# A change to a kernel

A Trainium2 kernel in Tile. Each change is traced through the code before it is run; then its result is given, and at the end why.

## The inputs

From the reference program:

~~~python
D_MODEL = 2048
BATCH = 1
SEQ = 512
DEPTH = 1
N_MIXERS = 2
GRID_W = 64
N_HEADS = 16
HEAD_DIM = D_MODEL // N_HEADS
WIN_H_MAX = 8
WIN_W = 16
CONV_WIDTH = 31
D_FF = 4 * D_MODEL
N_CONV_LAYERS = (DEPTH + N_MIXERS - 1) // N_MIXERS
N_NA_LAYERS = DEPTH // N_MIXERS
NORM_EPS = 1e-5
kernel_name = "hybrid_conformer_natten_encoder"
_drawn_inputs = setup_inputs
def setup_inputs(seed: int = 0) -> dict:
    key = jax.random.key(seed)
    ks = jax.random.split(key, 24)
    def nrm(k, shape, scale):
        return jax.random.normal(k, shape, jnp.float32) * scale
    d = D_MODEL
    return {
        "x": nrm(ks[0], (BATCH, SEQ, d), 1.0),
        "norm_mix_g": 1.0 + nrm(ks[1], (DEPTH, d), 0.02),
        "norm_ffn_g": 1.0 + nrm(ks[2], (DEPTH, d), 0.02),
        "final_norm_g": 1.0 + nrm(ks[3], (d,), 0.02),
        "conv_w_pw1": nrm(ks[4], (N_CONV_LAYERS, d, 2 * d), d ** -0.5),
        "conv_b_pw1": nrm(ks[5], (N_CONV_LAYERS, 2 * d), 0.02),
        "conv_w_dw": nrm(ks[6], (N_CONV_LAYERS, CONV_WIDTH, d), CONV_WIDTH ** -0.5),
        "conv_b_dw": nrm(ks[7], (N_CONV_LAYERS, d), 0.02),
        "conv_ln_g": 1.0 + nrm(ks[8], (N_CONV_LAYERS, d), 0.02),
        "conv_ln_b": nrm(ks[9], (N_CONV_LAYERS, d), 0.02),
        "conv_w_pw2": nrm(ks[10], (N_CONV_LAYERS, d, d), d ** -0.5),
        "conv_b_pw2": nrm(ks[11], (N_CONV_LAYERS, d), 0.02),
        "na_w_qkv": nrm(ks[12], (N_NA_LAYERS, d, 3 * d), d ** -0.5),
        "na_b_qkv": nrm(ks[13], (N_NA_LAYERS, 3 * d), 0.02),
        "na_rpb": nrm(ks[14], (N_NA_LAYERS, N_HEADS, 2 * WIN_H_MAX - 1, 2 * WIN_W - 1), 0.1),
        "na_w_o": nrm(ks[15], (N_NA_LAYERS, d, d), d ** -0.5),
        "na_b_o": nrm(ks[16], (N_NA_LAYERS, d), 0.02),
        "ffn_w_up": nrm(ks[17], (DEPTH, d, D_FF), d ** -0.5),
        "ffn_w_down": nrm(ks[18], (DEPTH, D_FF, d), D_FF ** -0.5),
    }
def setup_inputs(seed=0):
    import zlib
    import numpy as np
    out = dict(_drawn_inputs(seed))
    spreads = {}
    factors = {'norm_mix_g': 4.394,
     'norm_ffn_g': 3.32,
     'final_norm_g': 8.683,
     'conv_b_pw1': 4.394,
     'conv_ln_g': 4.199,
     'conv_ln_b': 4.88,
     'conv_b_pw2': 3.203,
     'conv_b_dw': 7.13}
    for name, (base, spread) in spreads.items():
        noise = np.random.default_rng([zlib.crc32(name.encode()), seed]).standard_normal(out[name].shape)
        drawn = base * np.exp(spread * noise) if base else spread * noise
        out[name] = __import__('jax').numpy.asarray(drawn.astype(out[name].dtype))
    for name, factor in factors.items():
        out[name] = (out[name] * factor).astype(out[name].dtype)
    return out
~~~

## The kernel

This version passes the check below.

~~~python
from contextlib import ExitStack
import concourse.bass as bass
import concourse.tile as tile
from concourse import mybir
from concourse.masks import make_identity
from concourse._compat import with_exitstack
F32 = mybir.dt.float32
F32R = mybir.dt.float32r
AF = mybir.ActivationFunctionType
ALU = mybir.AluOpType
PSUM = bass.MemoryType.PSUM
P = 128
T = 512
D = 2048
DFF = 8192
NK = D // P
CW = 31
HALF = CW // 2
UW = T + CW - 1
EPS = 1e-5
C_GMIX, C_GFFN, C_GFIN, C_BA, C_BG, C_BDW, C_LNG, C_LNB, C_BPW2 = (16 * i for i in range(9))
HT = T // 2
EDGE = HT + 16
WBUFS = 3
FORM_AT = {(0, 2): 6, (1, 0): 7}
FIRST_UNITS = [(u, p) for u in range(2) for p in range(3)] + [(0, 3), (1, 3)]
POOL_TAPS = [5, 5, 6, 5] * 3 + [6, 5, 9]
LAST_POOL, LAST_PE = (7, 7), (7, 12)
PE_TAPS = max(LAST_PE)
SHIFT_FROM = 2
WARM = 8
FIRST_POOL = 8
SUM_AT, SCALE_AT = (0, 15), (1, 13)
PE_AT = 4
SPLIT_AT = (1, 4)
NEXT_AT = 7
LN_AT = ((0, 1, 0), (0, 2, 0), (0, 2, 3))
LN_FIRST = (3, 6)
UNIT = 256
N_UNITS = DFF // UNIT
FIN_POOL = (4, 8), ()
@with_exitstack
def conformer_layer(ctx: ExitStack, tc: tile.TileContext, xT, vecs, wdw, w1, w2, wupb, wdn, outT):
    nc = tc.nc
    const = ctx.enter_context(tc.tile_pool(name="const", bufs=1))
    acts = ctx.enter_context(tc.tile_pool(name="acts", bufs=1))
    wpool = ctx.enter_context(tc.tile_pool(name="wpool", bufs=WBUFS))
    pp = ctx.enter_context(tc.tile_pool(name="pp", bufs=1, space=PSUM))
    ctx.enter_context(tc.manual_schedule(engines={mybir.EngineType.PE}))
    vec = const.tile([P, 144], F32, name="vec")
    ones = const.tile([P, P], F32, name="ones")
    nc.vector.memset(ones, 1.0)
    ident = const.tile([P, P], F32, name="ident")
    make_identity(nc, ident)
    tiny = const.tile([P, 1], F32, name="tiny")
    nc.scalar.activation(out=tiny, in_=ones[:, 0:1], func=AF.Sigmoid)
    invd = const.tile([P, 2], F32, name="invd")
    nc.vector.memset(invd[:, 0:1], 1.0 / D)
    nc.vector.memset(invd[:, 1:2], -1.0 / D)
    nmean = const.tile([P, P], F32, name="nmean")
    nc.vector.memset(nmean, -1.0 / P)
    mhalf = const.tile([P, 4], F32, name="mhalf")
    nc.vector.memset(mhalf, -0.5)
    slots = [acts.tile([P, 7, T], F32R, name=f"slot{i}") for i in range(5)]
    def hl(k):
        return tuple(slots[n // 7][:, n % 7, :] for n in (2 * k, 2 * k + 1))
    def col(base, k):
        return vec[:, base + k : base + k + 1]
    pieces = []
    w1v = w1.rearrange("(k p) (s c) -> p s k c", p=P, s=2)
    for k in range(0, NK, 2):
        pieces.append((w1v[:, :, k : k + 2, 0 : 2 * P], [P, 2, 2, 2 * P]))
    for j in range(2, NK):
        for k in range(0, NK, 4):
            pieces.append((w1v[:, :, k : k + 4, j * P : (j + 1) * P], [P, 2, 4, P]))
    n_p1 = len(pieces)
    def wide(w, r0, c0):
        pieces.append((w[r0 : r0 + 2 * P, c0 : c0 + 512].rearrange("(k p) c -> p k c", p=P), [P, 2, 512]))
    for g in range(4):
        for k in range(0, NK, 2):
            wide(w2, k * P, g * 512)
    BLOCKS = [P, 2, 4, P]
    piece_of = {}
    def up_piece(u, p):
        piece_of[u, p] = len(pieces)
        pieces.append((wupb[u, p], BLOCKS))
    def down_pieces(units):
        for g in range(4):
            for u in units:
                wide(wdn, u * UNIT, g * 512)
    jobs = [("up", FIRST_UNITS)]
    for u in range(2, N_UNITS):
        jobs.append(("up", [(u, p) for p in range(4)]))
        if u % 2 == 0 and 2 <= u < N_UNITS - 2:
            jobs.append(("down", (u - 2, u - 1)))
    jobs.append(("down", tuple(range(N_UNITS - 4, N_UNITS))))
    for kind, what in jobs:
        if kind == "up":
            for u, p in what:
                up_piece(u, p)
        else:
            down_pieces(what)
    raws, prepped = {}, {}
    state = {"raw": 0, "prep": 0}
    def fetch(upto):
        while state["raw"] < min(upto, len(pieces)):
            i = state["raw"]
            src, shape = pieces[i]
            r = wtile(i, "wr", F32)
            if i < n_p1:
                for s in range(2):
                    nc.sync.dma_start(out=r[:, s], in_=src[:, s])
            elif shape is BLOCKS:
                nc.sync.dma_start(out=r.rearrange("p a b c -> p (a b c)"), in_=src)
            else:
                nc.sync.dma_start(out=r, in_=src)
            raws[i] = r
            state["raw"] += 1
    def home(i, tag):
        if i == n_p1 and tag != "wr":
            return ph1, tag, 1
        if (i < n_p1 and i % 4 == 3) or i == n_p1 + 4:
            return ph1, tag + "4", 1
        return wpool, tag, WBUFS
    def wtile(i, tag, dtype, shape=None):
        pool, tag, bufs = home(i, tag)
        return pool.tile(shape or pieces[i][1], dtype, tag=tag, name=f"{tag}{i}", bufs=bufs)
    def split_hi(i):
        r = raws[i]
        if i == len(pieces) - 1:
            prepped[i] = slots[1][:, 0:2], slots[1][:, 2:4]
        else:
            prepped[i] = wtile(i, "wh", F32R), wtile(i, "wl", F32R)
        nc.scalar.copy(out=prepped[i][0], in_=r)
    def split_lo(i, eng):
        r = raws.pop(i)
        hi, lo = prepped[i]
        eng.tensor_tensor(out=lo, in0=r, in1=hi.bitcast(F32), op=ALU.subtract)
    def split_blocks(i):
        r = raws.pop(i)
        s = wpool.tile(BLOCKS, F32, tag="ws", name=f"ws{i}", bufs=2)
        hr, hs = (wpool.tile([P, 2, n, P], F32R, tag="wh", name=f"wh{i}_{n}", bufs=WBUFS) for n in (3, 4))
        lr, ls = (wpool.tile([P, 2, n, P], F32R, tag="wl", name=f"wl{i}_{n}", bufs=WBUFS) for n in (3, 4))
        prepped[i] = (hr, lr), (hs, ls)
        nc.scalar.copy(out=hr, in_=r[:, :, 1:4])
        nc.vector.tensor_tensor(
            out=s[:, :, 0:2], in0=r[:, :, 1:3], in1=r[:, :, 0:1].to_broadcast([P, 2, 2, P]), op=ALU.add
        )
        nc.vector.tensor_add(out=s[:, :, 2], in0=s[:, :, 0], in1=r[:, :, 2])
        nc.vector.tensor_add(out=s[:, :, 3], in0=s[:, :, 2], in1=r[:, :, 3])
        nc.vector.tensor_tensor(out=lr, in0=r[:, :, 1:4], in1=hr.bitcast(F32), op=ALU.subtract)
        nc.scalar.copy(out=hs, in_=s)
        nc.vector.tensor_tensor(out=ls, in0=s, in1=hs.bitcast(F32), op=ALU.subtract)
    def prep(upto):
        fetch(upto + 2)
        while state["prep"] < min(upto, len(pieces)):
            i = state["prep"]
            state["prep"] += 1
            if pieces[i][1] is BLOCKS:
                split_blocks(i)
                continue
            split_hi(i)
            split_lo(i, nc.gpsimd if FIRST_POOL <= i < n_p1 else nc.vector)
    def mm3(out, wh, wl, xh, xl, start, stop, **kw):
        nc.tensor.matmul(out, lhsT=wh, rhs=xh, start=start, stop=False, **kw)
        nc.tensor.matmul(out, lhsT=wh, rhs=xl, start=False, stop=False, **kw)
        nc.tensor.matmul(out, lhsT=wl, rhs=xh, start=False, stop=stop, **kw)
    banks_of = {"mm": 4, "x": 3, "y": 1}
    def bank(tag, name):
        return pp.tile([P, T], F32, tag=tag, name=name, bufs=banks_of[tag])
    def diag(r, name, pool):
        n = r.shape[1]
        tag, bufs = ("diag", 2) if pool is ph1 else ("z", 3)
        dg = pool.tile([P, 4, P], F32, tag=tag, name=f"dg_{name}", bufs=bufs)[:, 0:n]
        nc.vector.tensor_tensor(
            out=dg,
            in0=ident[:, None, :].to_broadcast([P, n, P]),
            in1=r[:, :, None].to_broadcast([P, n, P]),
            op=ALU.mult,
        )
        return dg
    def spread(dg, out, start=True):
        nc.tensor.matmul(
            out, lhsT=ones, rhs=dg.rearrange("p a b -> p (a b)"), start=start, stop=True, skip_group_check=True
        )
        return out
    def colsum(b, c0, parts, t0, n, first, last, neg=0):
        for i, part in enumerate(parts):
            for t in range(n):
                nc.tensor.matmul(
                    b[:, c0 + t : c0 + t + 1],
                    lhsT=part[:, t0 + t * P : t0 + (t + 1) * P],
                    rhs=invd[:, neg : neg + 1],
                    start=first and i == 0 and t == 0,
                    stop=last and i == len(parts) - 1,
                    skip_group_check=True,
                )
    def rms_scale(b, name, pool, n=4):
        ms = pool.tile([P, n], F32, tag=f"ms{n}", name=f"ms_{name}", bufs=2)
        nc.vector.tensor_scalar_add(out=ms, in0=b[:, 0:n], scalar1=EPS)
        r = pool.tile([P, n], F32, tag=f"rr{n}", name=f"rr_{name}", bufs=2)
        nc.gpsimd.tensor_tensor(out=r, in0=ms, in1=mhalf[:, 0:n], op=ALU.pow)
        return diag(r, name, pool)
    p1 = ExitStack()
    ph1 = p1.enter_context(tc.tile_pool(name="ph1", bufs=2, reuse_waits="tile"))
    warm = bank("y", "warm")
    for _ in range(WARM):
        nc.tensor.matmul(warm[:, 0:P], lhsT=ones, rhs=ones, start=True, stop=True)
    xg = [ph1.tile([P, 4, T], F32, tag=f"v{g}", name=f"x{g}", bufs=1) for g in range(4)]
    def load_x(k, n=1):
        nc.sync.dma_start(
            out=xg[k // 4][:, k % 4 : k % 4 + n, :],
            in_=xT[k * P : (k + n) * P].rearrange("(k p) t -> p k t", p=P),
        )
    nc.scalar.dma_start(out=vec, in_=vecs)
    for i in range(8):
        raws[i] = wtile(i, "wr", F32)
        prepped[i] = wtile(i, "wh", F32R), wtile(i, "wl", F32R)
        if i < 2:
            for kk in range(2):
                load_x(2 * i + kk)
                nc.sync.dma_start(out=raws[i][:, :, kk], in_=pieces[i][0][:, :, kk])
        else:
            for s in range(2):
                nc.sync.dma_start(out=raws[i][:, s], in_=pieces[i][0][:, s])
            load_x(2 * i, 2)
    state["raw"] = state["prep"] = 8
    wd = ph1.tile([P, NK, CW], F32, name="wd", bufs=1)
    nc.sync.dma_start(out=wd, in_=wdw)
    ubuf = [ph1.tile([P, UW], F32, tag=f"u{i}", name=f"u{i}", bufs=1) for i in range(3)]
    for u in ubuf:
        nc.gpsimd.memset(u[:, 0:HALF], 0.0)
        nc.gpsimd.memset(u[:, HALF + T : UW], 0.0)
    def x_of(k):
        return xg[k // 4][:, k % 4, :]
    def split_scaled(k, src, g):
        hi, lo = hl(k)
        nc.scalar.activation(out=hi, in_=src, func=AF.Copy, scale=g)
        nc.vector.scalar_tensor_tensor(
            out=lo, in0=src, scalar=g, in1=hi.bitcast(F32), op0=ALU.mult, op1=ALU.subtract
        )
        return hi, lo
    ah, al = [None] * NK, [None] * NK
    ssp = bank("x", "ssx")
    ss = ph1.tile([P, T], F32, tag="S", name="ss", bufs=1)
    sqx = {}
    def square_x(k):
        sqx[k] = ph1.tile([P, T], F32, tag=("sq", "vt")[len(sqx) % 2], name=f"sqx{k}")
        nc.scalar.activation(out=sqx[k], in_=x_of(k), func=AF.Square)
    def add_x(k):
        if k == 0:
            nc.vector.tensor_copy(out=ssp, in_=sqx[k])
        else:
            nc.vector.tensor_add(out=ss if k == NK - 1 else ssp, in0=sqx[k], in1=ssp)
    ordered = {mybir.EngineType.DVE, mybir.EngineType.Activation, mybir.EngineType.Pool}
    with tc.manual_schedule(engines=ordered):
        for k in range(NK):
            ah[k], al[k] = split_scaled(k, x_of(k), col(C_GMIX, k))
            i, kk = divmod(k, 2)
            if i < 2 or kk == 0:
                part = slice(kk, kk + 1 + (i > 1))
                r, (hi, lo) = raws[i][:, :, part], prepped[i]
                nc.scalar.copy(out=hi[:, :, part], in_=r)
                nc.vector.tensor_tensor(
                    out=lo[:, :, part], in0=r, in1=hi[:, :, part].bitcast(F32), op=ALU.subtract
                )
            square_x(k)
            if k:
                add_x(k - 1)
        add_x(NK - 1)
    for i in range(8):
        raws.pop(i)
    def pw1(j, t0=0, n=T, more=False, hooks=None):
        pa, pg = bank("mm", f"pa{j}_{t0}")[:, 0:n], bank("mm", f"pg{j}_{t0}")[:, 0:n]
        for k in range(0, NK, 4):
            i = 4 * j + k // 4
            prep(min(i + 4, n_p1))
            wh, wl = prepped[i] if more else prepped.pop(i)
            for kk in range(4):
                if hooks and k + kk in hooks:
                    hooks[k + kk]()
                xh, xl = ah[k + kk][:, t0 : t0 + n], al[k + kk][:, t0 : t0 + n]
                for s, b in ((0, pa), (1, pg)):
                    mm3(b, wh[:, s, kk], wl[:, s, kk], xh, xl, k + kk == 0, k + kk == NK - 1)
        return pa, pg
    def first_pairs(hooks):
        banks = [[bank("mm", f"p{a}{j}") for a in "ag"] for j in range(2)]
        steps = [(j, k) for k in range(12) for j in range(2)] + [(j, k) for j in range(2) for k in range(12, NK)]
        for j, k in steps:
            if k % 4 == 0 and k >= 4:
                prep(8 + k // 4 - (1 - j if k < 12 else 0))
            if (j, k) in hooks:
                hooks[j, k]()
            wh, wl = prepped[k // 2]
            c = slice(j * P, (j + 1) * P)
            for w, x, stop in ((wh, ah[k], False), (wh, al[k], False), (wl, ah[k], k == NK - 1)):
                for s in range(2):
                    nc.tensor.matmul(
                        banks[j][s], lhsT=w[:, s, k % 2, c], rhs=x, start=k == 0 and x is ah[k] and w is wh, stop=stop
                    )
        for i in range(8):
            prepped.pop(i)
        return banks
    vg = [None] * 4
    box = {}
    def glu(j, pa, pg, t0=0):
        n = pa.shape[1]
        r = box["rmix"][:, t0 : t0 + n]
        tg = ph1.tile([P, T], F32, tag="tg", name=f"tg{j}_{t0}", bufs=1)[:, 0:n]
        nc.vector.tensor_mul(out=tg, in0=pg, in1=r)
        nc.scalar.activation(out=tg, in_=tg, func=AF.Sigmoid, bias=col(C_BG, j))
        nc.vector.tensor_mul(out=pa, in0=pa, in1=r)
        nc.vector.scalar_tensor_tensor(
            out=ubuf[j % 3][:, HALF + t0 : HALF + t0 + n],
            in0=pa,
            scalar=col(C_BA, j),
            in1=tg,
            op0=ALU.add,
            op1=ALU.mult,
        )
    def conv_parts(j, npool, t0=0, n=T, npe=0):
        u = ubuf[j % 3][:, t0 : t0 + n + CW - 1]
        vt = ph1.tile([P, T], F32, tag="vt", name=f"vt{j}_{t0}")[:, 0:n]
        if t0 == 0:
            box["chain"] = [bank("x", f"acc{j}_{i}") for i in range(2)]
        chain = [b[:, t0 : t0 + n] for b in box["chain"]]
        end = CW - npe
        pc = []
        def on_pool(c):
            pm = ph1.tile([P, T], F32, tag="pm", name=f"pm{j}_{t0}_{c}", bufs=3)[:, 0:n]
            if c == 0:
                nc.scalar.activation(
                    out=pm, in_=u[:, 0:n], func=AF.Identity, scale=wd[:, j, 0:1], bias=col(C_BDW, j)
                )
                pc.append(pm)
                return
            nc.scalar.activation(out=pm, in_=u[:, c : c + n], func=AF.Copy, scale=wd[:, j, c : c + 1])
            pn = ph1.tile([P, T], F32, tag="pc", name=f"pc{j}_{t0}_{c}")[:, 0:n]
            nc.gpsimd.tensor_add(out=pn, in0=pc[-1], in1=pm)
            pc.append(pn)
        def on_vector(c):
            acc = chain[(c - npool) % 2]
            src = acc
            if c == npool and j >= SHIFT_FROM:
                src = box["kbs"] if t0 else box["kb"][:, 0:n]
            elif c < npool + 2:
                w = wd[:, j, c : c + 1]
                if n == T:
                    nc.scalar.activation(out=acc, in_=u[:, c : c + n], func=AF.Copy, scale=w)
                else:
                    nc.vector.tensor_scalar_mul(out=acc, in0=u[:, c : c + n], scalar1=w)
                return
            nc.vector.scalar_tensor_tensor(
                out=acc if c < end - 1 else vt,
                in0=u[:, c : c + n],
                scalar=wd[:, j, c : c + 1],
                in1=src,
                op0=ALU.mult,
                op1=ALU.add,
            )
        def join():
            nc.vector.tensor_add(out=vt, in0=vt, in1=chain[(end - npool) % 2])
        return on_pool, on_vector, join, vt, pc
    def conv(j, npool):
        on_pool, on_vector, join, vt, pc = conv_parts(j, npool)
        for c in range(npool):
            on_pool(c)
        on_vector(npool + 1)
        for c in (npool, *range(npool + 2, CW)):
            on_vector(c)
        join()
        if j % 4 == 0:
            vg[j // 4] = ph1.tile([P, 4, T], F32, tag=f"v{j // 4}", name=f"v{j // 4}", bufs=1)
        nc.gpsimd.tensor_add(out=vg[j // 4][:, j % 4], in0=vt, in1=pc[-1])
    def conv_pe(acce, t0, n, i0, i1, npe, start=True):
        u = ubuf[(NK - 1) % 3]
        for i in range(i0, i1):
            c = CW - 1 - i
            nc.tensor.matmul(
                acce[:, t0 : t0 + n],
                lhsT=box["dgw"][:, i],
                rhs=u[:, t0 + c : t0 + c + n],
                start=start and i == 0,
                stop=i == npe - 1,
                skip_group_check=True,
            )
    def shift():
        box["kb"] = bank("y", "kb")
        nc.tensor.matmul(box["kb"], lhsT=nmean, rhs=vg[0][:, 0, :], start=True, stop=True)
        box["kbs"] = ph1.tile([P, HT], F32, name="kbs", bufs=1)
        nc.scalar.copy(out=box["kbs"], in_=box["kb"][:, HT:T])
    def sums(j):
        v = vg[j // 4][:, j % 4, :]
        if j < SHIFT_FROM:
            nc.vector.tensor_add(out=v, in0=v, in1=box["kb"])
        sq = ph1.tile([P, T], F32, tag="sq", name=f"sq{j}")
        nc.scalar.activation(out=sq, in_=v, func=AF.Square)
        box[j] = (v, sq)
        if j == NK - 2:
            return
        if j == 0:
            box["S"] = ph1.tile([P, T], F32, tag="S", name="S", bufs=1)
            box["Q"] = ph1.tile([P, T], F32, tag="Q", name="Q", bufs=1)
            nc.gpsimd.tensor_copy(out=box["S"], in_=v)
            nc.gpsimd.tensor_copy(out=box["Q"], in_=sq)
        else:
            nc.gpsimd.tensor_add(out=box["S"], in0=box["S"], in1=v)
            nc.gpsimd.tensor_add(out=box["Q"], in0=box["Q"], in1=sq)
    def x_sum():
        with tc.high_priority():
            b = bank("x", "cs_mix")
            colsum(b, 0, [ss], 0, 4, True, True)
            box["dg"] = rms_scale(b, "mix", ph1)
    def x_scale():
        with tc.high_priority():
            box["rmix"] = ph1.tile([P, T], F32, name="rmix", bufs=1)
            nc.scalar.copy(out=box["rmix"], in_=spread(box["dg"], bank("x", "sp_mix")))
    held = first_pairs({SUM_AT: x_sum, SCALE_AT: x_scale})
    for j in range(2):
        glu(j, *held[j])
    conv(0, POOL_TAPS[0])
    for j in range(2, NK - 1):
        banks = pw1(j)
        glu(j, *banks)
        if j == 3:
            shift()
            for i in range(2):
                sums(i)
        if j >= 2:
            conv(j - 1, POOL_TAPS[j - 1])
            if j >= 3:
                sums(j - 1)
        if j == NK - 3:
            box["dgw"] = ph1.tile([P, PE_TAPS, P], F32, tag="xn", name="dgw", bufs=1)
            for i in range(PE_TAPS):
                c = CW - 1 - i
                nc.scalar.activation(out=box["dgw"][:, i], in_=ident, func=AF.Copy, scale=wd[:, NK - 1, c : c + 1])
    last = NK - 1
    halves = (slice(0, HT), slice(HT, T))
    banks_a = pw1(last, 0, EDGE, more=True)
    fetch(n_p1 + 5)
    state["prep"] = n_p1 + 5
    split_hi(n_p1)
    split_lo(n_p1, nc.vector)
    glu(last, *banks_a)
    conv(last - 1, POOL_TAPS[last - 1])
    sums(last - 1)
    banks_b = pw1(last, HT, HT)
    S, Q = box["S"], box["Q"]
    sqlast = ph1.tile([P, T], F32, tag="sq", name="sqlast")
    vlast = vg[last // 4][:, last % 4]
    mus = ph1.tile([P, T], F32, name="mus", bufs=1)
    sh, sl = zip(*(hl(k) for k in range(NK)))
    st = [{}, {}]
    def ln_sums(h):
        t0, b = HT * h, stat[h]
        colsum(b, 0, [S, box[last - 1][0]], t0, 2, True, False, 1)
        colsum(b, 2, [Q, box[last - 1][1]], t0, 2, False, False)
    def ln_last(h):
        t0, b = HT * h, stat[h]
        colsum(b, 0, [vlast], t0, 2, False, True, 1)
        colsum(b, 2, [sqlast], t0, 2, False, True)
    def ln_square(h):
        nc.scalar.activation(out=sqlast[:, halves[h]], in_=vlast[:, halves[h]], func=AF.Square)
    def ln_diag_mean(h):
        st[h]["dm"] = diag(stat[h][:, 0:2], f"mu{h}", ph1)
    def ln_mean(h):
        b = rstd[:, 0:HT]
        spread(st[h]["dm"], b)
        nc.scalar.copy(out=mus[:, halves[h]], in_=b)
    def ln_m2(h):
        st[h]["m2"] = ph1.tile([P, 2], F32, name=f"m2{h}", bufs=1)
        nc.scalar.activation(out=st[h]["m2"], in_=stat[h][:, 0:2], func=AF.Square)
    def ln_var(h):
        st[h]["var"] = ph1.tile([P, 2], F32, name=f"var{h}", bufs=1)
        nc.vector.tensor_sub(out=st[h]["var"], in0=stat[h][:, 2:4], in1=st[h]["m2"])
    def ln_guard(h):
        v = st[h]["var"]
        nc.vector.tensor_scalar(out=v, in0=v, scalar1=0.0, scalar2=EPS, op0=ALU.max, op1=ALU.add)
    def ln_power(h):
        st[h]["r"] = ph1.tile([P, 2], F32, name=f"lnr{h}", bufs=1)
        nc.gpsimd.tensor_tensor(out=st[h]["r"], in0=st[h]["var"], in1=mhalf[:, 0:2], op=ALU.pow)
    def ln_diag_scale(h):
        st[h]["dr"] = diag(st[h]["r"], f"lnr{h}", ph1)
    def ln_scale(h):
        spread(st[h]["dr"], scale_of[h], h == 1)
    tmp = {}
    def ln_a(k, h):
        t = ph1.tile([P, HT], F32, tag="lt", name=f"lt{k}_{h}", bufs=4)
        nc.gpsimd.tensor_add(out=t, in0=vg[k // 4][:, k % 4, halves[h]], in1=mus[:, halves[h]])
        tmp["t", k, h] = t
    def ln_b(k, h):
        t = tmp["t", k, h]
        nc.vector.tensor_mul(out=t, in0=t, in1=scale_of[h])
        s = ph1.tile([P, HT], F32, tag="ls", name=f"ls{k}_{h}")
        nc.scalar.activation(out=s, in_=t, func=AF.Silu, scale=col(C_LNG, k), bias=col(C_LNB, k))
        nc.scalar.copy(out=sh[k][:, halves[h]], in_=s)
        tmp["s", k, h] = s
    def ln_c(k, h):
        nc.vector.tensor_sub(
            out=sl[k][:, halves[h]], in0=tmp["s", k, h], in1=sh[k][:, halves[h]].bitcast(F32)
        )
    def ln(k):
        t = ph1.tile([P, T], F32, tag="pc", name=f"lt{k}")
        nc.gpsimd.tensor_add(out=t, in0=vg[k // 4][:, k % 4], in1=mus)
        t2 = ph1.tile([P, T], F32, tag="vt", name=f"lu{k}")
        for h in range(2):
            nc.vector.tensor_mul(out=t2[:, halves[h]], in0=t[:, halves[h]], in1=scale_of[h])
        s = ph1.tile([P, T], F32, tag="pm", name=f"ls{k}", bufs=3)
        nc.scalar.activation(out=s, in_=t2, func=AF.Silu, scale=col(C_LNG, k), bias=col(C_LNB, k))
        nc.scalar.copy(out=sh[k], in_=s)
        nc.vector.tensor_sub(out=sl[k], in0=s, in1=sh[k].bitcast(F32))
    def ln_step(k, h, n=8):
        if k + 2 < n:
            ln_a(k + 2, h)
        ln_b(k, h)
    def second_steps(k0, k1):
        for k in range(k0, k1):
            some_pool(1 + (k < 3))
            ln_step(k, 0)
            some(1 + (k < 3))
            if k > 2:
                ln_c(k - 1, 0)
            if k == LN_FIRST[0]:
                split_lo(n_p1 + 2, nc.vector)
            if k == 3:
                split_hi(n_p1 + 3)
    with tc.manual_schedule(engines=ordered):
        acc0 = bank("mm", "acce0")
        npool, npe = LAST_POOL[0], LAST_PE[0]
        on_pool, on_vector, join, vt, pc = conv_parts(last, npool, 0, HT, npe)
        for c in range(npool):
            on_pool(c)
            if c in SPLIT_AT:
                split_hi(n_p1 + 1 + SPLIT_AT.index(c))
        conv_pe(acc0, 0, HT, 0, npe, npe)
        cols, rstd = bank("y", "cols"), bank("x", "acce1")
        stat, scale_of = (cols, rstd), (cols[:, HT:T], rstd[:, HT:T])
        ln_sums(0)
        for c in range(npool, CW - npe):
            on_vector(c)
        join()
        v = vlast[:, halves[0]]
        nc.vector.tensor_add(out=v, in0=pc[-1], in1=acc0[:, halves[0]])
        nc.vector.tensor_add(out=v, in0=v, in1=vt)
        ln_square(0)
        ln_last(0)
        glu(last, *(b[:, EDGE - HT : HT] for b in banks_b), EDGE)
        npool1, npe1 = LAST_POOL[1], LAST_PE[1]
        on_pool1, on_vector1, join1, vt1, pc1 = conv_parts(last, npool1, HT, HT, npe1)
        taps, pool_taps = list(range(npool1, CW - npe1)), list(range(npool1))
        def some(n, on=on_vector1, of=taps):
            for _ in range(n):
                if of:
                    on(of.pop(0))
        def some_pool(n):
            some(n, on_pool1, pool_taps)
        ln_m2(0)
        ln_diag_mean(0)
        ln_var(0)
        ln_guard(0)
        ln_power(0)
        nc.scalar.activation(out=tiny, in_=ones[:, 0:1], func=AF.Silu)
        ln_mean(0)
        some(2)
        ln_diag_scale(0)
        ln_scale(0)
        conv_pe(rstd, HT, HT, 0, PE_AT, npe1, False)
        ln_a(0, 0)
        ln_a(1, 0)
        some_pool(2)
        some(1)
        ln_step(0, 0)
        ln_step(1, 0)
        some(1)
        ln_c(0, 0)
        some_pool(2)
        some(1)
        ln_c(1, 0)
        split_lo(n_p1 + 1, nc.vector)
        second_steps(2, LN_FIRST[0])
    def second_taps():
        conv_pe(rstd, HT, HT, PE_AT, npe1, npe1, False)
        ln_sums(1)
        with tc.manual_schedule(engines=ordered):
            second_steps(*LN_FIRST)
            some_pool(99)
            some(99)
            ln_c(LN_FIRST[1] - 1, 0)
            join1()
            v = vlast[:, halves[1]]
            nc.vector.tensor_add(out=v, in0=pc1[-1], in1=rstd[:, halves[1]])
            nc.vector.tensor_add(out=v, in0=v, in1=vt1)
            ln_square(1)
    def second_sums():
        ln_last(1)
        with tc.manual_schedule(engines=ordered):
            ln_step(LN_FIRST[1], 0)
            split_lo(n_p1 + 3, nc.vector)
            ln_m2(1)
            ln_diag_mean(1)
            ln_var(1)
            ln_guard(1)
            ln_power(1)
            ln_c(LN_FIRST[1], 0)
            ln_step(LN_FIRST[1] + 1, 0)
            ln_diag_scale(1)
            ln_c(LN_FIRST[1] + 1, 0)
    def second_scale():
        ln_mean(1)
        ln_scale(1)
        with tc.manual_schedule(engines=ordered):
            ln_a(0, 1)
            for k in range(8):
                if k < 7:
                    ln_a(k + 1, 1)
                ln_b(k, 1)
                if k:
                    ln_c(k - 1, 1)
                if k == NEXT_AT:
                    split_hi(n_p1 + 4)
                    split_lo(n_p1 + 4, nc.gpsimd)
            ln_c(7, 1)
        for k in range(8, NK):
            ln(k)
        p1.close()
    ng = {"n": 0}
    pi = {"i": n_p1}
    def group(nk, rows_hi, rows_lo, hooks=None, split=0):
        n = ng["n"]
        ng["n"] += 1
        banks = box["banks"] = [bank("mm" if n % 2 == 0 else "xxxy"[m], f"g{n}_{m}") for m in range(4)]
        i0 = pi["i"]
        pi["i"] += nk // 2
        spans = [(h * HT, HT, p) for h in range(2) for p in range(split)]
        spans += [(0, T, p) for p in range(split, nk // 2)]
        for t0, w, p in spans:
            prep(i0 + p + 3 if t0 or w == T else min(i0 + p + 3, i0 + split))
            wh, wl = prepped[i0 + p]
            tok = slice(t0, t0 + w)
            order = [(kk, m) for kk in range(2) for m in range(4)]
            if w < T:
                order = [(kk, m) for m in range(4) for kk in range(2)]
            for kk, m in order:
                if hooks and kk == 0 and (t0, p, m) in hooks:
                    hooks[t0, p, m]()
                k = 2 * p + kk
                c = slice(m * P, (m + 1) * P)
                mm3(
                    banks[m][:, tok],
                    wh[:, kk, c],
                    wl[:, kk, c],
                    rows_hi[k][:, tok],
                    rows_lo[k][:, tok],
                    k == 0 and t0 == 0,
                    k == nk - 1,
                    skip_group_check=split > 0,
                )
        return banks
    OF_RAW = ((3, 3, 0), (6, 0, 0), (4, 1, 0))
    OF_SUM = ((0, 3, 1), (2, 2, 1), (1, 1, 1), (5, 2, 0))
    T4_OF, blocks_of = [], {}
    def pair_operand(kt):
        if kt < 3:
            return ph2.tile([P, 7, 2, HT], F32R, tag=f"T{kt}", name=f"T{kt}", bufs=1)
        return slots[kt - 3].rearrange("p a (h t) -> p a h t", h=2)
    def form(kt, b):
        t1, t2, t3, t4, b11, b12, b21, b22 = (b[:, i] for i in range(8))
        nc.vector.tensor_sub(out=t3, in0=b12, in1=b22)
        nc.vector.tensor_sub(out=t1, in0=b22, in1=b21)
        nc.vector.scalar_tensor_tensor(out=t2, in0=t3, scalar=-1.0, in1=b21, op0=ALU.mult, op1=ALU.subtract)
        nc.vector.tensor_add(out=t4, in0=t2, in1=b11)
    def place(kt, b):
        o = pair_operand(kt)
        nc.scalar.copy(out=o[:, :, 0], in_=b[:, 0:7])
        nc.vector.tensor_tensor(out=o[:, :, 1], in0=b[:, 0:7], in1=o[:, :, 0].bitcast(F32), op=ALU.subtract)
        assert len(T4_OF) == kt
        T4_OF.append(o)
    hT = []
    Q2 = None
    for g in range(4):
        hooks = {}
        if g == 0:
            hooks = dict(zip(LN_AT, (second_taps, second_sums, second_scale)))
        if g == 3:
            hooks = {(0, 2 + 2 * i, 0): (lambda kt: lambda: place(kt, blocks_of[kt]))(3 + i) for i in range(3)}
        banks = group(NK, sh, sl, hooks, split=4 if g == 0 else 0)
        if g == 0:
            ph2 = ctx.enter_context(tc.tile_pool(name="ph2", bufs=2, reuse_waits="tile"))
            for i in range(4):
                t = ph2.tile([P, 4, T], F32, tag=f"h{i}", name=f"h{i}", bufs=1)
                nc.sync.dma_start(out=t, in_=xT[i * 4 * P : (i + 1) * 4 * P].rearrange("(k p) t -> p k t", p=P))
                hT.append(t)
            Q2 = ph2.tile([P, T], F32, tag="Q2", name="Q2", bufs=1)
        for m in range(4):
            k = 4 * g + m
            h = hT[g][:, m, :]
            nc.vector.scalar_tensor_tensor(
                out=h, in0=banks[m], scalar=col(C_BPW2, k), in1=h, op0=ALU.add, op1=ALU.add
            )
            if m % 2 == 0:
                blocks = ph2.tile([P, 8, HT], F32, tag="z", name=f"blocks{k // 2}", bufs=3)
            at = 4 + m % 2 * 2
            nc.scalar.activation(
                out=blocks[:, at : at + 2].rearrange("p a b -> p (a b)"), in_=h, func=AF.Copy, scale=col(C_GFFN, k)
            )
            sq = ph2.tile([P, T], F32, tag="W", name=f"sqh{k}", bufs=1)
            nc.scalar.activation(out=sq, in_=h, func=AF.Square)
            if k == 0:
                nc.gpsimd.tensor_copy(out=Q2, in_=sq)
            else:
                nc.gpsimd.tensor_add(out=Q2, in0=Q2, in1=sq)
            if m % 2:
                blocks_of[k // 2] = blocks
                if g < 3:
                    form(k // 2, blocks)
                if k // 2 < 3:
                    place(k // 2, blocks)
    def ffn_sum(b):
        colsum(b, 0, [Q2], 0, 4, False, True)
        box["dg"] = rms_scale(b, "ffn", ph2)
    def ffn_scale():
        r2 = box["r2"] = ph2.tile([P, T], F32, tag="Q2", name="r2", bufs=1)
        nc.scalar.copy(out=r2, in_=spread(box["dg"], bank("mm", "sp_ffn")))
    z_of = {}
    unit_banks = {}
    def up(parts):
        for u, p in parts:
            if u not in unit_banks:
                n = ng["n"]
                ng["n"] += 1
                unit_banks[u] = [bank("mm" if n % 2 == 0 else "xxxy"[m], f"u{u}_{m}") for m in range(4)]
            banks = unit_banks[u]
            i = pi["i"]
            pi["i"] += 1
            assert i == piece_of[u, p]
            prep(i + 2)
            if len(T4_OF) < 8 and (u, p) in FORM_AT:
                kt = FORM_AT[u, p]
                form(kt, blocks_of[kt])
                place(kt, blocks_of[kt])
            if (u, p) == FIRST_UNITS[-2]:
                ffn_sum(unit_banks[1][0][:, HT:T])
            for (wh, wl), of in zip(prepped.pop(i), (OF_RAW, OF_SUM)):
                for kk in range(2):
                    kt = 2 * p + kk
                    for b, (x, q, half) in enumerate(of):
                        out = banks[q][:, half * HT : half * HT + HT]
                        xh, xl = T4_OF[kt][:, x, 0], T4_OF[kt][:, x, 1]
                        first = kt == 0 and (of is OF_RAW or (q, half) == (2, 1))
                        mm3(out, wh[:, kk, b], wl[:, kk, b], xh, xl, first, kt == 7, skip_group_check=True)
                if (u, p) == FIRST_UNITS[-1] and of is OF_RAW:
                    ffn_scale()
                    activate(0, box["c0"])
            if p == 3:
                c = combine(u, unit_banks.pop(u))
                if u:
                    activate(u, c)
                else:
                    box["c0"] = c
    def combine(u, banks):
        def two(b):
            return b.rearrange("p (a t) -> p a t", a=2)
        c = ph2.tile([P, 6, HT], F32, tag="W", name=f"c{u}", bufs=1)
        q1 = c[:, 0]
        def bc(a):
            return a[:, None, :].to_broadcast([P, 2, HT])
        nc.scalar.copy(out=q1, in_=banks[0][:, 0:HT])
        nc.vector.tensor_tensor(out=c[:, 2:6:2], in0=two(banks[1]), in1=bc(q1), op=ALU.add)
        nc.vector.tensor_tensor(out=c[:, 3:6:2], in0=two(banks[2]), in1=bc(c[:, 4]), op=ALU.add)
        nc.vector.tensor_tensor(out=c[:, 0:2], in0=two(banks[3]), in1=bc(c[:, 5]), op=ALU.subtract)
        nc.vector.tensor_sub(out=c[:, 3], in0=c[:, 3], in1=banks[3][:, HT:T])
        return c
    def activate(u, c):
        t = c[:, 0:4].rearrange("p (m a) t -> p m (a t)", m=2)
        nc.vector.scalar_tensor_tensor(
            out=t, in0=t, scalar=0.0, in1=box["r2"][:, None, :].to_broadcast([P, 2, T]), op0=ALU.max, op1=ALU.mult
        )
        nc.scalar.activation(out=t, in_=t, func=AF.Square)
        if u == N_UNITS - 1:
            zh, zl = slots[0][:, 0:2], slots[0][:, 2:4]
        else:
            z = ph2.tile([P, 2, 2, T], F32R, tag="z", name=f"z{u}", bufs=3)
            zh, zl = z[:, 0], z[:, 1]
        nc.scalar.copy(out=zh, in_=t)
        nc.vector.tensor_sub(out=zl, in0=t, in1=zh.bitcast(F32))
        z_of[u] = [(zh[:, m], zl[:, m]) for m in range(2)]
    Q3 = None
    for kind, what in jobs[:-1]:
        if kind == "up":
            up(what)
            continue
        zh, zl = zip(*(t for u in what for t in z_of[u]))
        for g in range(4):
            banks = group(2 * len(what), zh, zl)
            for m in range(4):
                h = hT[g][:, m, :]
                nc.vector.tensor_add(out=h, in0=h, in1=banks[m])
    last_units = jobs[-1][1]
    zh, zl = zip(*(t for u in last_units for t in z_of[u]))
    kc = len(zh)
    Q3 = ph2.tile([P, T], F32, tag="Q2", name="Q3", bufs=1)
    sqo = [ph2.tile([P, 7, T], F32, tag=f"T{i}", name=f"sqo{i}", bufs=1) for i in range(3)]
    def sq_of(k):
        return sqo[k // 7][:, k % 7, :]
    for g in range(3):
        banks = group(kc, zh, zl)
        for m in range(4):
            k = 4 * g + m
            h = hT[g][:, m, :]
            nc.vector.tensor_add(out=h, in0=h, in1=banks[m])
            sq = sq_of(k)
            nc.scalar.activation(out=sq, in_=h, func=AF.Square)
            nc.scalar.activation(out=h, in_=h, func=AF.Copy, scale=col(C_GFIN, k))
            if k == 0:
                nc.vector.tensor_copy(out=Q3, in_=sq)
            else:
                nc.vector.tensor_add(out=Q3, in0=Q3, in1=sq)
    sqs = [sq_of(12 + m) for m in range(4)]
    def finish(t0):
        tok = slice(t0, t0 + HT)
        with tc.manual_schedule(engines=ordered):
            for m in range(4):
                h = hT[3][:, m, tok]
                nc.vector.tensor_add(out=h, in0=h, in1=box["banks"][m][:, tok])
                nc.scalar.activation(out=sqs[m][:, tok], in_=h, func=AF.Square)
                if t0 == 0 and m:
                    nc.vector.tensor_add(out=Q3[:, tok], in0=Q3[:, tok], in1=sqs[m - 1][:, tok])
            if t0 == 0:
                nc.vector.tensor_add(out=Q3[:, tok], in0=Q3[:, tok], in1=sqs[3][:, tok])
            for m in range(4):
                h = hT[3][:, m, tok]
                nc.scalar.activation(out=h, in_=h, func=AF.Copy, scale=col(C_GFIN, 12 + m))
    def fin_sum(t0=0):
        if t0 == 0:
            b = bank("mm", "cs_fin0")
            colsum(b, 0, [Q3], t0, 2, True, True)
        else:
            b = box["csb"]
            colsum(b, 0, sqs, t0, 2, False, True)
        with tc.manual_schedule(engines=ordered):
            box["dg"] = rms_scale(b, f"fin{t0}", ph2, 2)
    def fin_head():
        box["csb"] = bank("mm", "cs_finb")
        colsum(box["csb"], 0, [Q3], HT, 2, True, False)
    def fin_scale(t0=0):
        tok = slice(t0, t0 + HT)
        rf = spread(box["dg"], bank("mm", f"sp_fin{t0}")[:, 0:HT])
        rfs = ph2.tile([P, T], F32, tag="W", name=f"rfs{t0}", bufs=1)[:, 0:HT]
        with tc.manual_schedule(engines=ordered):
            if FIN_POOL[t0 > 0]:
                nc.scalar.copy(out=rfs, in_=rf)
            for i, (g, m, n) in enumerate(fin_parts):
                h2 = hT[g][:, m : m + n, tok]
                if i in FIN_POOL[t0 > 0]:
                    nc.gpsimd.tensor_mul(out=h2, in0=h2, in1=rfs[:, None, :].to_broadcast([P, n, HT]))
                else:
                    nc.vector.tensor_mul(out=h2, in0=h2, in1=rf[:, None, :].to_broadcast([P, n, HT]))
        for g, m, n in fin_parts:
            k = 4 * g + m
            nc.sync.dma_start(
                out=outT[k * P : (k + n) * P, tok].rearrange("(k p) t -> p k t", p=P),
                in_=hT[g][:, m : m + n, tok],
            )
    fin_parts = [(0, 0, 1), (0, 1, 1)] + [(i // 2, i % 2 * 2, 2) for i in range(1, 8)]
    group(
        kc,
        zh,
        zl,
        {(HT, 0, 0): lambda: finish(0), (HT, 0, 3): fin_sum, (HT, 1, 2): fin_scale, (HT, 3, 0): fin_head},
        split=kc // 2,
    )
    finish(HT)
    fin_sum(HT)
    fin_scale(HT)
def kernel(**inputs):
    import numpy as np
    import concourse.bacc as bacc
    from concourse.bass_utils import run_bass_kernel_spmd
    a = {k: np.asarray(v) for k, v in inputs.items()}
    def cols(v):
        return v.reshape(-1, P).T
    def blocks(w):
        w = w.reshape(4, 2, 2, P, N_UNITS, 2, P)
        w = np.stack([w[:, :, 1, :, :, 0], w[:, :, 0, :, :, 0], w[:, :, 1, :, :, 1], w[:, :, 0, :, :, 1]], axis=4)
        return np.ascontiguousarray(w.transpose(3, 0, 2, 1, 4, 5)).reshape(N_UNITS, 4, P, 8 * P)
    arrays = {
        "xT": np.ascontiguousarray(a["x"][0].T),
        "vecs": np.ascontiguousarray(
            np.concatenate(
                [
                    cols(a["norm_mix_g"][0]),
                    cols(a["norm_ffn_g"][0]),
                    cols(a["final_norm_g"]),
                    cols(a["conv_b_pw1"][0]),
                    cols(a["conv_b_dw"][0]),
                    cols(a["conv_ln_g"][0]),
                    cols(a["conv_ln_b"][0]),
                    cols(a["conv_b_pw2"][0]),
                ],
                axis=1,
            )
        ),
        "wdw": np.ascontiguousarray(a["conv_w_dw"][0].reshape(CW, NK, P).transpose(2, 1, 0)),
        "w1": np.ascontiguousarray(a["conv_w_pw1"][0]),
        "w2": np.ascontiguousarray(a["conv_w_pw2"][0]),
        "wupb": blocks(a["ffn_w_up"][0]),
        "wdn": np.ascontiguousarray(a["ffn_w_down"][0]),
    }
    nc = bacc.Bacc("TRN2", target_bir_lowering=False, num_devices=1, dynamic_dma_scratch_size=1024)
    args = [
        nc.dram_tensor(n, v.shape, mybir.dt.from_np(v.dtype), kind="ExternalInput").ap() for n, v in arrays.items()
    ]
    out = nc.dram_tensor("outT", (D, T), F32, kind="ExternalOutput").ap()
    with tile.TileContext(nc, schedule_with_timeline_sim=True) as tc:
        conformer_layer(tc, *args, out)
    r = run_bass_kernel_spmd(nc, [arrays], core_ids=[0])
    return np.ascontiguousarray(r.results[0]["outT"].T)[None]
~~~

## The check

Each version is built for the chip and then run in the instruction-level simulator with its race detector on. The run must end, and the outputs must be finite and agree with the reference within bounds. A version can fail by a data race, a semaphore race, a deadlock, NaN or inf, wrong values, a read of memory that it has not written, or a refusal by the build. The simulator fills memory that was never written with NaN and refuses most reads of bytes that still belong to an earlier tile. Tile gives a tile its slot at its first write; tiles of one tag take their slots in the order in which the code first writes them, while other ready work may be reordered; a deadlock over slots is found when the kernel is built. The race detector takes semaphore waits and drains, with what follows from them, as order. Queue order serves between TensorE's matmuls and transposes, except in the row-tile case below; on another engine it does not order a compute instruction's write after an earlier compute instruction's read, whatever the distance. It also counts as data races, when nothing orders them, two engines on one PSUM bank and 32-partition quadrant, reads included; two matmuls from different row tiles of one tiling mode into one bank and quadrant; and two Pool instructions in which different Q7 cores both read or both write the same 16 partitions, the cores being counted from each operand's start partition. A wait on an engine's compute instruction covers its earlier compute instructions. Most reads of SBUF or PSUM bytes last written under another tensor's name are refused, padding included.

## Change 1, to the kernel above

~~~diff
--- before.py
+++ after.py
@@ -38,7 +38,7 @@
 LN_FIRST = (3, 6)
 UNIT = 256
 N_UNITS = DFF // UNIT
-FIN_POOL = (4, 8), ()
+FIN_POOL, FIN_CUT = (4, 8), 5
 @with_exitstack
 def conformer_layer(ctx: ExitStack, tc: tile.TileContext, xT, vecs, wdw, w1, w2, wupb, wdn, outT):
     nc = tc.nc
@@ -171,6 +171,8 @@
     def diag(r, name, pool):
         n = r.shape[1]
         tag, bufs = ("diag", 2) if pool is ph1 else ("z", 3)
+        if pool is wpool:
+            tag, bufs = "ws", 2
         dg = pool.tile([P, 4, P], F32, tag=tag, name=f"dg_{name}", bufs=bufs)[:, 0:n]
         nc.vector.tensor_tensor(
             out=dg,
@@ -195,12 +197,12 @@
                     stop=last and i == len(parts) - 1,
                     skip_group_check=True,
                 )
-    def rms_scale(b, name, pool, n=4):
+    def rms_scale(b, name, pool, n=4, dpool=None):
         ms = pool.tile([P, n], F32, tag=f"ms{n}", name=f"ms_{name}", bufs=2)
         nc.vector.tensor_scalar_add(out=ms, in0=b[:, 0:n], scalar1=EPS)
         r = pool.tile([P, n], F32, tag=f"rr{n}", name=f"rr_{name}", bufs=2)
         nc.gpsimd.tensor_tensor(out=r, in0=ms, in1=mhalf[:, 0:n], op=ALU.pow)
-        return diag(r, name, pool)
+        return diag(r, name, dpool or pool)
     p1 = ExitStack()
     ph1 = p1.enter_context(tc.tile_pool(name="ph1", bufs=2, reuse_waits="tile"))
     warm = bank("y", "warm")
@@ -626,13 +628,14 @@
         p1.close()
     ng = {"n": 0}
     pi = {"i": n_p1}
-    def group(nk, rows_hi, rows_lo, hooks=None, split=0):
+    def group(nk, rows_hi, rows_lo, hooks=None, split=0, cuts=None):
         n = ng["n"]
         ng["n"] += 1
+        cuts = cuts or ((0, HT), (HT, HT))
         banks = box["banks"] = [bank("mm" if n % 2 == 0 else "xxxy"[m], f"g{n}_{m}") for m in range(4)]
         i0 = pi["i"]
         pi["i"] += nk // 2
-        spans = [(h * HT, HT, p) for h in range(2) for p in range(split)]
+        spans = [(t0, w, p) for t0, w in cuts for p in range(split)]
         spans += [(0, T, p) for p in range(split, nk // 2)]
         for t0, w, p in spans:
             prep(i0 + p + 3 if t0 or w == T else min(i0 + p + 3, i0 + split))
@@ -817,62 +820,93 @@
             else:
                 nc.vector.tensor_add(out=Q3, in0=Q3, in1=sq)
     sqs = [sq_of(12 + m) for m in range(4)]
-    def finish(t0):
-        tok = slice(t0, t0 + HT)
+    cuts = (0, HT), (HT, P), (HT + P, P)
+    def finish(i):
+        t0, n = cuts[i]
+        tok = slice(t0, t0 + n)
         with tc.manual_schedule(engines=ordered):
             for m in range(4):
                 h = hT[3][:, m, tok]
                 nc.vector.tensor_add(out=h, in0=h, in1=box["banks"][m][:, tok])
                 nc.scalar.activation(out=sqs[m][:, tok], in_=h, func=AF.Square)
-                if t0 == 0 and m:
+                if i == 0 and m:
                     nc.vector.tensor_add(out=Q3[:, tok], in0=Q3[:, tok], in1=sqs[m - 1][:, tok])
-            if t0 == 0:
+            if i == 0:
                 nc.vector.tensor_add(out=Q3[:, tok], in0=Q3[:, tok], in1=sqs[3][:, tok])
             for m in range(4):
                 h = hT[3][:, m, tok]
                 nc.scalar.activation(out=h, in_=h, func=AF.Copy, scale=col(C_GFIN, 12 + m))
-    def fin_sum(t0=0):
-        if t0 == 0:
+    def fin_head():
+        box["csb"] = bank("mm", "cs_finb")
+        colsum(box["csb"], 0, [Q3], HT, 2, True, False)
+    def fin_sum(i):
+        t0, n = cuts[i]
+        if i == 0:
             b = bank("mm", "cs_fin0")
             colsum(b, 0, [Q3], t0, 2, True, True)
         else:
-            b = box["csb"]
-            colsum(b, 0, sqs, t0, 2, False, True)
+            b = box["csb"][:, i - 1 : i]
+            colsum(b, 0, sqs, t0, 1, False, True)
         with tc.manual_schedule(engines=ordered):
-            box["dg"] = rms_scale(b, f"fin{t0}", ph2, 2)
-    def fin_head():
-        box["csb"] = bank("mm", "cs_finb")
-        colsum(box["csb"], 0, [Q3], HT, 2, True, False)
-    def fin_scale(t0=0):
-        tok = slice(t0, t0 + HT)
-        rf = spread(box["dg"], bank("mm", f"sp_fin{t0}")[:, 0:HT])
-        rfs = ph2.tile([P, T], F32, tag="W", name=f"rfs{t0}", bufs=1)[:, 0:HT]
+            box["dg"] = rms_scale(b, f"fin{i}", ph2, n // P, wpool)
+    def fin_spread(i):
+        n = cuts[i][1]
+        box["rf"] = spread(box["dg"], bank("mm", f"sp_fin{i}")[:, 0:n])
+        if i == 0:
+            box["rfs"] = ph2.tile([P, T], F32, tag="W", name="rfs", bufs=1)[:, 0:n]
+            with tc.manual_schedule(engines=ordered):
+                nc.scalar.copy(out=box["rfs"], in_=box["rf"])
+    def fin_scale(i, some):
+        t0, w = cuts[i]
+        tok = slice(t0, t0 + w)
         with tc.manual_schedule(engines=ordered):
-            if FIN_POOL[t0 > 0]:
-                nc.scalar.copy(out=rfs, in_=rf)
-            for i, (g, m, n) in enumerate(fin_parts):
+            for j in some:
+                g, m, n = fin_parts[j]
                 h2 = hT[g][:, m : m + n, tok]
-                if i in FIN_POOL[t0 > 0]:
-                    nc.gpsimd.tensor_mul(out=h2, in0=h2, in1=rfs[:, None, :].to_broadcast([P, n, HT]))
+                if i == 0 and j in FIN_POOL:
+                    nc.gpsimd.tensor_mul(out=h2, in0=h2, in1=box["rfs"][:, None, :].to_broadcast([P, n, w]))
                 else:
-                    nc.vector.tensor_mul(out=h2, in0=h2, in1=rf[:, None, :].to_broadcast([P, n, HT]))
-        for g, m, n in fin_parts:
+                    nc.vector.tensor_mul(out=h2, in0=h2, in1=box["rf"][:, None, :].to_broadcast([P, n, w]))
+        for j in some:
+            g, m, n = fin_parts[j]
             k = 4 * g + m
             nc.sync.dma_start(
                 out=outT[k * P : (k + n) * P, tok].rearrange("(k p) t -> p k t", p=P),
                 in_=hT[g][:, m : m + n, tok],
             )
     fin_parts = [(0, 0, 1), (0, 1, 1)] + [(i // 2, i % 2 * 2, 2) for i in range(1, 8)]
+    early, late = range(FIN_CUT), range(FIN_CUT, len(fin_parts))
+    def first_scale():
+        fin_spread(0)
+        fin_scale(0, early)
+    def second_finish():
+        finish(1)
+        fin_scale(0, late)
+    def second_scale_up():
+        fin_spread(1)
+        fin_scale(1, early)
+    t1, t2 = HT, HT + P
     group(
         kc,
         zh,
         zl,
-        {(HT, 0, 0): lambda: finish(0), (HT, 0, 3): fin_sum, (HT, 1, 2): fin_scale, (HT, 3, 0): fin_head},
+        {
+            (t1, 0, 0): lambda: finish(0),
+            (t1, 1, 1): lambda: fin_sum(0),
+            (t1, 2, 3): first_scale,
+            (t1, 3, 1): fin_head,
+            (t2, 0, 0): second_finish,
+            (t2, 1, 3): lambda: fin_sum(1),
+            (t2, 3, 2): second_scale_up,
+        },
         split=kc // 2,
+        cuts=cuts,
     )
-    finish(HT)
-    fin_sum(HT)
-    fin_scale(HT)
+    finish(2)
+    fin_scale(1, late)
+    fin_sum(2)
+    fin_spread(2)
+    fin_scale(2, range(len(fin_parts)))
 def kernel(**inputs):
     import numpy as np
     import concourse.bacc as bacc
~~~

### Trace

1. The diff, hunk by hunk.
 - `FIN_POOL, FIN_CUT = (4, 8), 5`: a flat tuple and a new constant.
 - `diag`: with `pool is wpool` the tag is "ws", bufs 2; shape [P, 4, P] F32.
 - `rms_scale`: new `dpool`; ms and rr stay in `pool`.
 - `group`: new `cuts`, by default the two halves; spans are built from it.
 - Tail: `finish`, `fin_sum`, `fin_spread`, `fin_scale` take an index into three cuts (0,256), (256,128), (384,128). Tags touched: "mm" (4 banks), "W", "ms2/ms1", "rr2/rr1", "ws".
 - Hooks: seven entries, keyed (t1,..) and (t2,..) with t1=256, t2=384.

2. `diag` in wpool. Tag "ws" exists with `BLOCKS` = [P,2,4,P] F32, 4096 bytes per partition, bufs=2. The new tile is 2048 bytes, so the slot size stays. The last "ws" user is `split_blocks` of the last up piece, consumed by `nc.scalar.copy(out=hs...)` and the `ls` subtraction, long before the tail. Three diags (fin0, fin1, fin2) need two slots: fin2 waits for the spread of fin0, which is issued at (t1,2,3), earlier than fin2. `ph1` calls: `pool is ph1` gives "diag", then `wpool` is not it. For the ffn call, `dpool or pool` is ph2, tag "z", as before.
 Bytes: the tile's writer is `nc.vector.tensor_tensor(out=dg...)` on [:, 0:n] and the spread reads exactly that n. Nothing unwritten is read.

3. New tags in ph2: n // P is 2 for i=0 and 1 for i=1,2. "ms1" and "rr1" are new, two bufs each, 4 bytes a column, padded at most 128 bytes or so per slot. The passing version already had "ms2"/"rr2" and "ms4"/"rr4". Growth is four small slots, at most about 512 bytes at 128 B each. Against that, nothing is removed from ph2: "z" stays for units. Is there room? Only a full sum tells; it needs adding up.

4. The sum in bytes per partition. const: vec 576, ones 512, ident 512, tiny, invd, mhalf small (up to 128 each padded), nmean 512: about 2.5 KiB. acts: 5 × 7×512×4 = 5 × 14336 = 71680. wpool: wr 3 × 4096, wh 3 × 4096, wl 3 × 4096 = 36864, where "wh" has a largest tile [P,2,4,P] of 4096; ws 2 × 4096 = 8192; total 45056. ph2: h0..h3 4 × 8192 = 32768; Q2 2048; z 3 × [8,256]×4 = 3 × 8192 = 24576; W 6×256×4 = 6144; T0..T2 3 × 14336 = 43008; small tags ms4, rr4, ms2, rr2 now plus ms1, rr1, 12 slots × up to 128 = 1536. ph2 is 108544 + 1536 = 110080.
 Total: 2560 + 71680 + 45056 + 110080 = 229376 at 128-byte padding of small tiles. The const sum in detail: 576 (padded 640) + 512×3 + tiny 128 + invd 128 + mhalf 128 = 2560. 224 KiB is 229376 bytes. The kernel sets `dynamic_dma_scratch_size=1024`, so the limit is about 229376 − 1024 = 228352 if that scratch is taken per partition. With padding at 128 the sum would exceed this by 1024, and the former kernel (8 small slots, 1024) sums to 228864, also above it by 512. Since the former kernel builds, the padding must be finer than 128 bytes.

5. Correcting the pad: with 32-byte granularity, const is 576 + 1536 + 96 = 2208; small ph2 slots 12 × 32 = 384. Total 2208 + 71680 + 45056 + 108544 + 384 = 227872, below 228352 by 480 bytes. The former was 227744. With a finer pad there is more room. Any pad p with the old total fitting must satisfy 3p + 8p ≤ 228352 − 227392 = 960, with 227392 the sum of the large tiles: 576+1536+71680+45056+108544 = 227392. So p ≤ 87; the new needs 15p ≤ 960, p ≤ 64. Pads of 32 or 64 both fit (64 exactly reaches 960). Pads that are powers of two close the question. Phase 1's space is not touched by this: "ms4" and "rr4" there are unchanged.

6. PE trip order. kc = 8, split = 4, spans (0,256,p0..3), (256,128,p0..3), (384,128,p0..3). w < T, so order is m outer, kk inner; hooks fire at kk == 0. Hook keys use p in 0..3, m in 0..3: all are reached. Weights: `prep(i0 + p + 3 if t0 ...)` is capped at `len(pieces)`; `min(i0+p+3, i0+4)` for the first span. All four last pieces must stay in use over three spans: wr/wh/wl have 3 bufs, and the last piece (`i == len(pieces) - 1`) goes to slots[1], so three pool pieces plus that one are live. No fifth piece is claimed. slots[1] was T4 data, finished by the last up. zh, zl of four units: units 28..30 in z (3 bufs), unit 31 in slots[0]. The former diag used "z" and had to wait for a z release, which is impossible before the last matmuls; was that a deadlock there? In the former, the z tags rotate over 3 bufs with units 28, 29, 30 live; the first `dg_fin0` reuses unit 28's slot, whose last read is in span 2. The release follows unit 28's rows, k = 0,1 = p 0 of the second half, issued before fin_scale at (HT,1,2). With three cuts that would block, which is why "ws" is used now.

7. PSUM "mm" (4 bufs). Groups: up pieces and down groups alternate by n. For the final group banks to leave "mm" free, n must be odd: pw2 groups 4 (n 0–3), up units 32, down jobs: u = 2,4,…,28 give 14 × 4 groups = 56, and the last job's 3: total 95, so the last n = 95, odd, on "xxxy". Mm is held by n = 94 (g=2), read by vector before `finish(0)`.
 Mm order now: cs_fin0, sp_fin0, cs_finb, sp_fin1, sp_fin2: five tiles, four slots. sp_fin2 reuses cs_fin0's bank, released by fin0's `tensor_scalar_add`. No cycle.

8. `start` in PSUM. cs_finb: `colsum(box["csb"], 0, [Q3], HT, 2, True, False)`: start=True only at t=0, column 0; column 1 overwrites since its bit is clear. Then fin_sum(1): b = csb[:, 0:1], `first` False, tokens 256..383 of sqs added; column 0. VectorE reads column 0 with PE later writing column 1 in the same bank: fin_sum(2) writes csb[:, 1:2], after finish(2). The vector read of column 0 is fin1's `ms`, and the write of column 1 is PE. Is it ordered? Tile serialises same-bank pairs of two engines within a tensor, and finish(2)'s matmul waits on sqs written after that DVE work. rms_scale with n=1 reads `b[:, 0:1]`; good. Invd column 0 is 1/D.

9. The final banks. Group banks g95 are read by `finish(0)` at (t1,0,0) on DVE over [:, 0:256] while PE writes columns 256.. of the same bank. The bank tracker makes the next PE write on bank m wait for the DVE read of that bank: with order m outer, hook (t1,0,0) fires before bank 0's next matmul, all four reads precede. At (t2,0,0) `second_finish` reads 256..383 of all four banks before the span-3 writes, likewise. Is `start` right? `k == 0 and t0 == 0`: only the first span sets it; later columns find clear bits and overwrite. The former had that for column 256 on; 384 on is the same bank. Row k=0, kk=0 first matmul per bank: in order m outer, t0=0, p=0, one per bank. `stop` at k == 7 is without effect.

10. Data for finish(1)'s tokens: h[:, 256:384] adds, sqs on those, scaling by gfin; Q3 for tokens 256.. holds only groups 0–2, and `fin_head` at (t1,3,1) reads it, written earlier. fin_sum(1) adds sqs for `t0=256`, n=1: `part[:, 256:384]`. fin_sum(2): 384:512. Correct.

11. `box["dg"]`, `box["rf"]` lifetimes. fin_scale(0, late) runs in second_finish at (t2,0,0), using rf of i=0: fin_spread(1) overwrites the name at (t2,3,2), later. fin_scale(1, late) comes after `finish(2)` and before fin_spread(2): rf is of i=1. fin_scale(1) does not touch rfs since `i == 0` guards it. rfs has FIN_POOL 4 early and 8 late, both i=0. The "W" tile rfs is written by one scalar copy, in full 256 columns.
 Part 8 is (3,2..3) scaled late; finish(0) wrote h[3] at tokens 0..255 in time. Part 6 is i=6 → (3,0). OK.

12. Does first_scale deadlock the ordered engines? DVE order: finish(0) adds, ms and dg at (t1,1,1), scale early after sp_fin0 matmul at (t1,2,3), which on PE comes before (t2,0,0); finish(1) after it in code order. PE at (t2,0,0) waits for finish(1)'s bank reads, which at most stand behind the first cut's scaling, early or late, in DVE's queue, which waits for a spread already issued. ffn_head's csb needs a free mm bank: third tile, free. Then finish(1) needs span 2 results only. At (t2,3,2) the spread waits on dg fin1, which follows `late` in code order; no later PE work is needed. No cycle.
 Pool's multiply runs on hT slices with both operands in SBUF: legal. Pool in code order: rr fin1's pow after the multiply at 8; no later PE work is needed.

13. Output DMA: each part and tok stores disjoint areas; 9 parts × 3 spans cover 0..511. outT rows: parts 0,1 and (0,2),(1,0)…(3,2): all 16. Column slices of 128 fp32 give 512-byte runs. `early`/`late` ranges are re-iterable, so the two loops over `some` both run.

14. Weighing: the tightest point is SBUF space, small by step 5; the riskiest access is the PE write of csb column 1 beside the vector read of column 0, closed by bank-wide ordering within one tensor and by the `sqs` dependency. Nothing found fails; the forecast is a pass.

Verdict before the run: it passes the check (chance of passing: 82 in 100).

### Result

The version passed the check. It also gave the right result on a Trainium2 chip.

## Why change 1 passed

A near version deadlocked:

~~~text
DeadlockException: Deadlock detected!
Tile dg_fin0_16937 (needed by I-16938, InstTensorTensor from kernel.py::175) is waiting for a slot of tag 'z' of pool 'ph2' (bufs=3); all of that tag's slots are held by z28_15352, z29_15871, z30_16110.
If the tiles on a line above must be live at the same time, raise bufs= for their tag or give some of them another tag.
  line 947, in kernel: with tile.TileContext(nc, schedule_with_timeline_sim=True) as tc:
~~~

From that version to this one:

~~~diff
--- before.py
+++ after.py
@@ -172,4 +172,6 @@
         n = r.shape[1]
         tag, bufs = ("diag", 2) if pool is ph1 else ("z", 3)
+        if pool is wpool:
+            tag, bufs = "ws", 2
         dg = pool.tile([P, 4, P], F32, tag=tag, name=f"dg_{name}", bufs=bufs)[:, 0:n]
         nc.vector.tensor_tensor(
@@ -196,10 +198,10 @@
                     skip_group_check=True,
                 )
-    def rms_scale(b, name, pool, n=4):
+    def rms_scale(b, name, pool, n=4, dpool=None):
         ms = pool.tile([P, n], F32, tag=f"ms{n}", name=f"ms_{name}", bufs=2)
         nc.vector.tensor_scalar_add(out=ms, in0=b[:, 0:n], scalar1=EPS)
         r = pool.tile([P, n], F32, tag=f"rr{n}", name=f"rr_{name}", bufs=2)
         nc.gpsimd.tensor_tensor(out=r, in0=ms, in1=mhalf[:, 0:n], op=ALU.pow)
-        return diag(r, name, pool)
+        return diag(r, name, dpool or pool)
     p1 = ExitStack()
     ph1 = p1.enter_context(tc.tile_pool(name="ph1", bufs=2, reuse_waits="tile"))
@@ -847,5 +849,5 @@
             colsum(b, 0, sqs, t0, 1, False, True)
         with tc.manual_schedule(engines=ordered):
-            box["dg"] = rms_scale(b, f"fin{i}", ph2, n // P)
+            box["dg"] = rms_scale(b, f"fin{i}", ph2, n // P, wpool)
     def fin_spread(i):
         n = cuts[i][1]
~~~

The place most likely to break is the slot of the diagonal that PE spreads in the middle of the last group. `first_scale` sits at `(t1, 2, 3)`, so that spread is issued on PE before any matmul of the cut that starts at token 384. Those later matmuls still read units 28, 29 and 30 from tag "z" of `ph2`; unit 31 lives in `slots[0]`. PE is manually scheduled, so code order holds there.

The near version called `rms_scale(b, f"fin{i}", ph2, n // P)`, and the diagonal took "z", `bufs=3`. The message names it: `dg_fin0_16937` waits while `z28_15352`, `z29_15871` and `z30_16110` hold every slot. The z28 slot frees only after the last cut's p = 0 matmuls, which stand behind the spread that needs the diagonal: a cycle.

The three differing places pass `wpool` as `dpool` and give it `tag, bufs = "ws", 2`, whose last user is `split_blocks` of the up pieces, finished by then. The kernel before the change kept "z" safely, because with two halves its spread came at `(HT, 1, 2)`, after unit 28's last read at p = 0 of the second half.

The deciding rule is the message's: a tile waits until a slot of its tag is released.

The trace in hindsight. The forecast was right. Step 6 decided it: it saw that three cuts would block a "z" diagonal and that "ws" avoids it. Step 14 weighed space and `csb` first instead.

False: step 6, "impossible before the last matmuls": in the former kernel z28 is released after p = 0 of the second half, as that step goes on to say. Step 11, "Part 6 is i=6 → (3,0)": part 6 is (2, 2, 2), and (3, 0, 2) is part 7. Step 12, "ffn_head's csb": it belongs to `fin_head`. Step 8, "finish(2)'s matmul": `finish` issues no matmul; the one that reads `sqs` and writes column 1 of `csb` is in `fin_sum(2)`.

The space sum in steps 4 and 5 rested on a guessed padding and scratch limit; the build settles that the kernel fits.

To carry over. When a reduction is moved earlier into a group cut into more spans, check, for each tile it claims, that the holder whose slot it reuses is last read before the PE instruction that needs it.
